# A change to a kernel

A Trainium2 kernel in raw Bass. Each change is traced through the code before it is run; then its result is given, and at the end why.

## The inputs

From the reference program:

~~~python
D_MODEL = 1024
BATCH = 1
SEQ = 128
DEPTH = 1
DEC_BATCH = 1
DEC_SEQ = 1024
PAST_LEN = 128
GRID_W = 64
CONV_WIDTH = D_MODEL // 2
MLSTM_HEADS = 4
MLSTM_DH = (D_MODEL // 2) // MLSTM_HEADS
MLSTM_W = MLSTM_HEADS * MLSTM_DH
MLSTM_CHUNK = 64
N_DIRS = 2
IN_COLS = 3 * CONV_WIDTH + 4 * MLSTM_W + 2 * N_DIRS * MLSTM_HEADS
PEER_HEADS = 8
PEER_DQ = 256
PEER_NKEYS = 128
PEER_N = PEER_NKEYS * PEER_NKEYS
PEER_TOPK = 16
PEER_BLOCK = 128
EPS = 1e-6
kernel_name = 'hymba_shortconv_bimlstm_peer_dit_step'
_drawn_inputs = setup_inputs
def setup_inputs(seed: int = 0) -> dict:
    key = jax.random.key(seed)
    ks = jax.random.split(key, 24)
    nrm = jax.random.normal
    D = D_MODEL
    f = jnp.float32
    return {
        'x_prompt': nrm(ks[0], (BATCH, SEQ, D), f),
        'x_sample': nrm(ks[1], (DEC_BATCH, DEC_SEQ, D), f),
        'state_C': 0.5 * nrm(ks[2], (DEC_BATCH, DEPTH, N_DIRS, MLSTM_HEADS, MLSTM_DH, MLSTM_DH), f),
        'state_n': 0.5 * nrm(ks[3], (DEC_BATCH, DEPTH, N_DIRS, MLSTM_HEADS, MLSTM_DH), f),
        'state_m': nrm(ks[4], (DEC_BATCH, DEPTH, N_DIRS, MLSTM_HEADS), f),
        'c': nrm(ks[5], (DEC_BATCH, D), f),
        'c_ctx': nrm(ks[6], (D,), f),
        'w_ada': 0.5 * D ** -0.5 * nrm(ks[7], (DEPTH, D, 6 * D), f),
        'b_ada': 0.01 * nrm(ks[8], (DEPTH, 6 * D), f),
        'g_norm1': 1.0 + 0.01 * nrm(ks[9], (DEPTH, D), f),
        'w_in': D ** -0.5 * nrm(ks[10], (DEPTH, D, IN_COLS), f),
        'b_igate': 0.1 * nrm(ks[11], (DEPTH, N_DIRS, MLSTM_HEADS), f),
        'b_fgate': 3.0 + 0.1 * nrm(ks[12], (DEPTH, N_DIRS, MLSTM_HEADS), f),
        'conv_w': 3.0 ** -0.5 * nrm(ks[13], (DEPTH, 3, CONV_WIDTH), f),
        'conv_b': 0.01 * nrm(ks[14], (DEPTH, CONV_WIDTH), f),
        'g_mlstm': 1.0 + 0.01 * nrm(ks[15], (DEPTH, MLSTM_HEADS, MLSTM_DH), f),
        'w_out': D ** -0.5 * nrm(ks[16], (DEPTH, D, D), f),
        'g_norm2': 1.0 + 0.01 * nrm(ks[17], (DEPTH, D), f),
        'peer_wq': D ** -0.5 * nrm(ks[18], (DEPTH, D, PEER_HEADS * PEER_DQ), f),
        'peer_k1': (PEER_DQ // 2) ** -0.5 * nrm(ks[19], (DEPTH, PEER_NKEYS, PEER_DQ // 2), f),
        'peer_k2': (PEER_DQ // 2) ** -0.5 * nrm(ks[20], (DEPTH, PEER_NKEYS, PEER_DQ // 2), f),
        'peer_u': D ** -0.5 * nrm(ks[21], (DEPTH, PEER_N, D), f),
        'peer_v': 0.3 * nrm(ks[22], (DEPTH, PEER_N, D), f),
        'g_final': 1.0 + 0.01 * nrm(ks[23], (D,), f),
    }
def setup_inputs(seed=0):
    import zlib
    import numpy as np
    out = dict(_drawn_inputs(seed))
    spreads = {}
    factors = {'state_C': 33.956,
     'state_n': 51.495,
     'state_m': 22.08,
     'g_norm1': 2.841,
     'conv_b': 44.738,
     'g_mlstm': 64.0,
     'g_norm2': 60.64,
     'g_final': 32.042}
    for name, (base, spread) in spreads.items():
        noise = np.random.default_rng([zlib.crc32(name.encode()), seed]).standard_normal(out[name].shape)
        drawn = base * np.exp(spread * noise) if base else spread * noise
        out[name] = __import__('jax').numpy.asarray(drawn.astype(out[name].dtype))
    for name, factor in factors.items():
        out[name] = (out[name] * factor).astype(out[name].dtype)
    return out
~~~

## The kernel

This version passes the check below. Parts that the changes do not touch are left out, as marked.

~~~python
from contextlib import ExitStack
import concourse.bass as bass
from concourse import mybir
ALU = mybir.AluOpType
ACT = mybir.ActivationFunctionType
F32 = mybir.dt.float32
U32 = mybir.dt.uint32
X = mybir.AxisListType.X
P = 128
D = 1024
KC = D // P
NT = 9
TOK = NT * P
BANK = 512
# ... lines 15 to 17 left out
PH = 8
TOPK = 16
KEYS = 128
EPS = 1e-6
# ... lines 22 to 34 left out
def modulation_stage(nc, ctx, t, ident, hT, room, gates, g_in, started):
# ... lines 36 to 40 left out
    with ExitStack() as own:
        def sb(name, shape):
            return own.enter_context(nc.sbuf_tensor(name, shape, F32))
        def psum(name, shape):
            return own.enter_context(nc.psum_tensor(name, shape, F32))
        def sem(name):
            return ctx.enter_context(nc.semaphore(name))
# ... lines 48 to 50 left out
        xt, square, st = sb("xt", [P, NT, D]), sb("square", [P, D]), sb("st", [P, NT, 4])
        g1, gain, shift = sb("g1", [P, KC]), sb("gain", [P, KC, 2]), sb("shift", [P, KC, 2])
        diag = sb("rstd_diag", [P, NT, P])
# ... lines 54 to 57 left out
        x_in = t["x_in"] = [sem(f"x_in{i}") for i in range(NT)]
# ... lines 59 to 61 left out
        turned, low_evicted, high_evicted = sem("turned"), sem("low_evicted"), sem("high_evicted")
# ... lines 63 to 67 left out
        with nc.Block() as block:
# ... lines 69 to 128 left out
            def _(pe):
# ... lines 130 to 139 left out
                def turn(i):
                    pe.wait_ge(scaled, i + 1)
                    if i >= FULL:
                        pe.wait_ge(low_evicted, i - FULL + 1)
                        pe.wait_ge(high_evicted, i - FULL + 1)
                    for k in range(KC):
                        last = nc.tensor.matmul(ps[i % FULL][:, k], xt[:, i, k * P:(k + 1) * P], diag[:, i],
                                                start=True, stop=True)
                    last.then_inc(turned, 1)
# ... lines 149 to 166 left out
            def _(dve):
# ... lines 168 to 171 left out
                def scale(i):
# ... lines 173 to 221 left out
def mod_vector(t, cond, v):
    return t["mod"][cond, v * D:(v + 1) * D].partition_broadcast(P)
def context_stage(nc, ctx, t, ident, hT, gates, s, room):
    W = DH + 1
    HD = HEADS * DH
    NL = NT - 1
# ... lines 228 to 232 left out
    h2 = s["ch2"]
    with ExitStack() as own:
        def sb(name, shape, dt=F32):
            return own.enter_context(nc.sbuf_tensor(name, shape, dt))
        def psum(name, shape):
            return own.enter_context(nc.psum_tensor(name, shape, F32))
        def sem(name):
            return ctx.enter_context(nc.semaphore(name))
# ... lines 241 to 247 left out
        x1, gate1, gain, shift = (slab[:, (KC + j) * D:(KC + j + 1) * D] for j in range(4))
# ... lines 249 to 256 left out
        cat = h2T[:]
        new, tmp = sb("new", [P, 2, HEADS, W]), sb("ctx_tmp", [P, HEADS, P])
        ends, newm = sb("ends", [HEADS, 3, NT]), sb("newm", [HEADS, 2])
        den, st = sb("ctx_den", [P, 2, HEADS]), sb("ctx_st", [P, 4])
# ... lines 261 to 269 left out
        iota, neg_best = sb("ctx_iota", [P, TOPK]), sb("ctx_neg_best", [P, 1])
# ... lines 271 to 291 left out
        cat_ready, mixed, mix_read = sem("c_cat_ready"), sem("c_mixed"), sem("c_mix_read")
        meansq, rooted, normed, turned, h2T_ready = (sem(n) for n in ("c_meansq", "c_rooted", "c_normed", "c_turned",
# ... lines 294 to 297 left out
        chosen, softened = sem("c_chosen"), sem("c_softened")
        first_done, first_taken = sem("c_first_done"), sem("c_first_taken")
        state_out = sem("c_state_out")
        with nc.Block() as block:
# ... lines 302 to 337 left out
            def _(pool):
# ... lines 339 to 341 left out
                nc.gpsimd.iota(iota[:], pattern=[[1, TOPK]], base=0, channel_multiplier=0,
                               allow_small_or_imprecise_dtypes=True)
# ... lines 344 to 353 left out
            def _(pe):
# ... lines 355 to 442 left out
                def query(h):
                    pe.wait_ge(wq_in[h % 4], WQ_BASE + 16 * (h // 4) + 16)
                    if h >= 2:
                        pe.wait_ge(q_copied, h - 1)
                    for half in range(2):
                        for k in range(KC):
                            last = nc.tensor.matmul(four[:, h % 2, half * P:(half + 1) * P],
                                                    wq[:, h % 4, k, half * P:(half + 1) * P], h2T[:, k, :],
                                                    start=(k == 0), stop=(k == KC - 1))
                    last.then_inc(q_done, 1)
# ... lines 453 to 460 left out
                pe.wait_ge(mix_read, 1)
                pe.wait_ge(h2T_ready, 1)
# ... lines 463 to 473 left out
            def _(act):
# ... lines 475 to 501 left out
                nc.scalar.activation(qT[:], pp[0][:], ACT.Copy, scale=float(DH) ** -0.5).then_inc(first_taken, 1)
# ... lines 503 to 514 left out
                nc.scalar.activation(den[:, 1, :], den[:, 0, :], ACT.Sqrt).then_inc(h_rooted, 1)
                act.wait_ge(meansq, 1)
                nc.scalar.activation(st[:, 2:3], st[:, 1:2], ACT.Sqrt).then_inc(rooted, 1)
                act.wait_ge(turned, 1)
                nc.scalar.copy(h2T[:], four[:, 2:4].rearrange("p b (k n) -> p (b k) n", n=P)).then_inc(h2T_ready, 1)
# ... lines 520 to 531 left out
                def soften(h):
                    act.wait_ge(chosen, h + 1)
                    nc.scalar.activation(ex[:, h], best[:], ACT.Exp, bias=neg_best[:],
                                         accum_out=z[:, h:h + 1]).then_inc(softened, 1)
# ... lines 536 to 550 left out
            def _(dve):
# ... lines 552 to 673 left out
                nc.vector.tensor_tensor(cat[:, HEADS:], tmp[:], cp[:, OG], ALU.mult).then_inc(cat_ready, 1)
# ... lines 675 to 678 left out
                nc.vector.tensor_tensor(h2[:], four[:, 0:2].rearrange("p b n -> p (b n)"), gate1, ALU.mult)\
                    .then_inc(mix_read, 1)
# ... lines 681 to 686 left out
                nc.vector.tensor_scalar(st[:, 1:2], st[:, 0:1], 1.0 / D, EPS, ALU.mult, ALU.add).then_inc(meansq, 1)
# ... lines 688 to 693 left out
                nc.vector.tensor_tensor(h2[:], h2[:], shift, ALU.add).then_inc(normed, 1)
                for h in range(PH):
# ... lines 696 to 747 left out
                    nc.vector.tensor_scalar(expert[:, 1, hs], picked[:, 0], 2.0, 1.0, ALU.mult, ALU.add)\
                        .then_inc(chosen, 1)
# ... lines 750 to 764 left out
    before = sum(region_of(x) == r for x in BODY[:j])
# ... lines 766 to 769 left out
def mixer_stage(nc, ctx, t, ident, hT, s, cx, wo, gfin, wo_in):
    W = DH + 1
    NL = NT - 1
    BESIDE = ((17, 10, 7, 6, 9, 15), (17, 10, 7, 6, 9, 15), (16, 9, 7, 6, 9, 14), (17, 10, 7))
    GELU_HEAD = 2
    with ExitStack() as own:
        def sb(name, shape):
            return own.enter_context(nc.sbuf_tensor(name, shape, F32))
        def sem(name):
            return ctx.enter_context(nc.semaphore(name))
# ... lines 780 to 794 left out
        acc = cx["acc"]
        region = [own.enter_context(nc.psum_tensor(f"region{r}", [P, 3 * BANK], F32)) for r in range(2)]
        w_in = s["w_in"]
        RS = cx["slots"]
        PICKS = PH * TOPK
        V_PICKS = sum(map(sum, BESIDE)) - PICKS
        cx["v_done"] = V_PICKS
        c_rows_in, c_read, c_gelued = cx["rows_in"], cx["read"], sem("c_gelued")
# ... lines 803 to 823 left out
        with nc.Block() as block:
            @block.sync
            def _(sp):
# ... lines 827 to 835 left out
                for h in range(HEADS):
                    for name in BODY:
# ... lines 838 to 849 left out
                        elif name == "bg" and h == HEADS - 1:
                            sp.wait_ge(jobs_done, job_done(h, "bg"))
                            for a in range(2):
                                sp.dma_start(wo[:, :, a * BANK:(a + 1) * BANK],
                                             t["w_out"][:, :, a * BANK:(a + 1) * BANK]).then_inc(wo_in[a], 16)
                            sp.dma_start(gfin, t["g_final"].partition_broadcast(P)).then_inc(wo_in[1], 16)
# ... lines 856 to 858 left out
            def _(pool):
                for r in range(2):
                    nc.gpsimd.memset(t["junk"][:, r:r + 1], 1.0).then_inc(free[r], 1)
                nc.gpsimd.memset(vtok[:, :, DH:W], 1.0)
                pool.drain()
                for d in range(2):
                    nc.gpsimd.memset(t["junk"][:, 2 + d:3 + d], 1.0).then_inc(mixed_out[d], 16)
                for k in range(PICKS + V_PICKS):
                    if k >= RS:
                        pool.wait_ge(c_read, k - RS + 1)
# ... lines 869 to 874 left out
            def _(pe):
# ... lines 876 to 883 left out
                def body(h):
# ... lines 885 to 892 left out
                    def turn(name, src):
                        for c in range(NL):
                            last = nc.tensor.transpose(tiles(name)[:, c], src[:, c * P:(c + 1) * P], ident[:])
                        last.then_inc(jobs_done, 1)
# ... lines 897 to 954 left out
            def _(act):
                EVICT = {"q": (qT, float(DH) ** -0.5), "k": (kT, 1.0), "v": (vT, 1.0)}
                def body(h):
                    def evict(name, out, src, func=ACT.Copy, scale=1.0):
                        act.wait_ge(jobs_done, job_done(h, name))
                        nc.scalar.activation(out, src, func, scale=scale).then_inc(free[region_of(name)], 1)
                    def evict_next(name):
                        if h < HEADS - 1:
                            out, scale = EVICT[name]
# ... lines 964 to 972 left out
                    def divide(d):
                        act.wait_ge(den_ready, h * 2 + (d + 1))
                        out = num if d else hsum
                        for c in range(NL):
                            last = nc.scalar.activation(out[:, c, :], wide_at(f"num{d}", c)[:, 0:DH], ACT.Copy,
                                                        scale=den[:, 1, c:c + 1])
                        last.then_inc(free[region_of(f"num{d}")], 1)
                    def squares():
                        act.wait_ge(combined, h + 1)
                        for c in range(NL):
                            last = nc.scalar.activation(kw[:, c, :], hsum[:, c, :], ACT.Square,
                                                        accum_out=den[:, 1, c:c + 1])
# ... lines 985 to 995 left out
                    nc.scalar.activation(den[:, 1, :], den[:, 0, :], ACT.Sqrt).then_inc(rooted, 1)
                    evict_next("q")
                    evict_next("v")
                def context_gelu():
                    act.wait_ge(c_read, PICKS)
# ... lines 1001 to 1004 left out
            def _(dve):
                nc.vector.memset(acc[:], 0.0)
                nc.vector.tensor_copy(cx["v_expert"], s["cexpert"][:, 1])
                done = [0]
                def context(until):
                    for k in range(done[0], until):
# ... lines 1011 to 1020 left out
                        row = ring[:, k % RS, :]
                        if k < PICKS:
                            nc.vector.tensor_tensor_reduce(out=row, in0=row, in1=s["ch2"][:], scale=1.0, scalar=0.0,
                                                           op0=ALU.mult, op1=ALU.add,
                                                           accum_out=dot[:, k:k + 1]).then_inc(c_read, 1)
                        else:
                            nc.vector.scalar_tensor_tensor(out=acc[:], in0=row, scalar=wt[:, k - PICKS:k - PICKS + 1],
                                                           in1=acc[:], op0=ALU.mult, op1=ALU.add).then_inc(c_read, 1)
# ... lines 1029 to 1032 left out
                def body(h):
# ... lines 1034 to 1064 left out
                    def combine(d):
# ... lines 1066 to 1075 left out
                        nc.vector.reciprocal(den[:, 1, :], den[:, 0, :]).then_inc(den_ready, 1)
# ... lines 1077 to 1110 left out
                    nc.vector.tensor_scalar(den[:, 0, :], den[:, 1, :], 1.0 / DH, EPS, ALU.mult, ALU.add)\
                        .then_inc(meansq, 1)
                    dve.wait_ge(rooted, h + 1)
                    nc.vector.reciprocal(den[:, 0, :], den[:, 1, :])
# ... lines 1115 to 1125 left out
def peer_stage(nc, ctx, t, ident, room, cx, wo, gfin, wo_in):
    NL = NT - 1
    RING = 8
    DIAG = 2
    UNIT = TOPK
# ... lines 1131 to 1137 stand in the diff
    BESIDE_MIX, BESIDE_QUERY = 16, 7
    with ExitStack() as own:
        def sb(name, shape, dt=F32):
            return own.enter_context(nc.sbuf_tensor(name, shape, dt))
        def psum(name, shape):
            return own.enter_context(nc.psum_tensor(name, shape, F32))
        def sem(name):
            return ctx.enter_context(nc.semaphore(name))
        wq = sb("wq", [P, KC, PH * 2 * P])
        keys = sb("keys", [P, 2, KEYS])
        uv = room.rearrange("p (s n) -> p s n", s=RING)
        h2, h2T, x1 = sb("h2", [P, D]), sb("h2T", [P, KC, P]), sb("x1", [P, D])
        next_x, next_h = sb("next_x", [P, D]), sb("next_h", [P, D])
# ... lines 1151 to 1157 stand in the diff
        sc = qs
        val, ind = sb("val", [P, 2, TOPK]), sb("ind", [P, 2, TOPK], U32)
        work = sb("work", [P, 2 * TOPK * TOPK])
        cand, cand2 = work[:, 0:TOPK * TOPK], work[:, TOPK * TOPK:]
        sc2 = work[:, TOPK * TOPK:].rearrange("p (s k) -> p s k", s=2)
        onehot = work[:].rearrange("p (k j) -> p k j", j=TOPK)
        best, pos = sb("best", [P, TOPK]), sb("pos", [P, TOPK], U32)
        where = sb("where", [P, 2, TOPK], U32)
        picked = sb("picked", [P, 2, TOPK])
        iota = sb("iota", [P, TOPK])
        expert = sb("expert", [P, 2, TOPK], U32)
        low = sb("neg_best", [P, 1])
        ex, z, rz = sb("ex", [P, 2, TOPK]), sb("z", [P, 2]), sb("rz", [P, 2])
# ... lines 1171 to 1178 stand in the diff
        mixed, mix_read, next_meansq, next_rooted = sem("mixed"), sem("mix_read"), sem("n_meansq"), sem("n_rooted")
        normed, turned, h2T_ready, handed = sem("h2_ready"), sem("h2_turned"), sem("h2T_ready"), sem("handed")
        rows_in = [sem(f"rows_in{s}") for s in range(RING)]
        q_done, q_copied, s_done, s_copied = sem("q_done"), sem("q_copied"), sem("s_done"), sem("s_copied")
        chosen, softened = sem("chosen"), sem("softened")
        dotted, gelued, weighed = sem("dotted"), sem("gelued"), sem("weighed")
# ... lines 1185 to 1193 stand in the diff
            @block.sync
            def _(sp):
                sp.dma_start(cat, t["cat"][0]).then_inc(cat_in, 16)
                sp.dma_start(next_x[:], t["x"][1]).then_inc(x_in, 16)
                sp.dma_start(g2, t["g_norm2"].partition_broadcast(P)).then_inc(latent_in, 16)
                for vector, v in ((gate1, 2), (gain, 4), (shift, 3)):
# ... lines 1200 to 1243 stand in the diff
                            ).then_inc(rows_in[k % RING], 16)
            @block.tensor
# ... lines 1246 to 1252 stand in the diff
                            last = nc.tensor.matmul(ps_q[:, half, :], wq[:, k, (2 * c + half) * P:(2 * c + half + 1) * P],
                                                    h2T[:, k, :], start=(k == 0), stop=(k == KC - 1))
# ... lines 1255 to 1261 stand in the diff
                    last.then_inc(s_done, 1)
                def mix_quarter(n, quarter):
# ... lines 1264 to 1271 stand in the diff
                                                stop=(k == KC - 1))
# ... lines 1273 to 1281 stand in the diff
                for quarter in range(4):
                    pe.wait_ge(wo_in[quarter // 2], 16 + 16 * (quarter // 2))
                    mix_quarter(0, quarter)
                turn(0)
                pe.wait_ge(first_in, 2 * 16)
# ... lines 1287 to 1318 stand in the diff
                    act.wait_ge(s_done, i * PH + (h + 1))
                    nc.scalar.copy(sc[:], ps_s[:]).then_inc(s_copied, 1)
                def soften(i, h):
                    act.wait_ge(chosen, i * PH + (h + 1))
                    nc.scalar.activation(ex[:, h % 2], best[:], ACT.Exp, bias=low[:],
                                         accum_out=z[:, h % 2:h % 2 + 1]).then_inc(softened, 1)
                def root_next(n):
                    act.wait_ge(next_meansq, n + 1)
                    nc.scalar.activation(next_st[:, 2:3], next_st[:, 1:2], ACT.Sqrt).then_inc(next_rooted, 1)
                def evict_h2T(n):
                    act.wait_ge(turned, n + 1)
                    nc.scalar.copy(h2T[:], ps_t[:].rearrange("p (k n) -> p k n", k=KC)).then_inc(h2T_ready, 1)
                root_next(0)
                evict_h2T(0)
# ... lines 1333 to 1363 stand in the diff
                    dve.drain()
                    dve.wait_ge(s_copied, i * PH + (h + 1))
                    carry_wait(nc, t, "dve")
                    nc.vector.max(val[:, 0, 0:8], sc[:, 0])
# ... lines 1368 to 1378 left out
                def choose_sums(i, h):
                    dve.drain()
                    nc.vector.tensor_tensor(cand.rearrange("p (a b) -> p a b", a=TOPK),
# ... lines 1382 to 1388 stand in the diff
                    dve.drain()
                    nc.vector.max_index(pos[:, 0:8], best[:, 0:8], cand)
                    nc.vector.match_replace(cand2, best[:, 0:8], cand, DROPPED)
# ... lines 1392 to 1396 left out
                def choose_experts(i, h):
# ... lines 1398 to 1411 left out
                    nc.vector.scalar_tensor_tensor(out=expert[:, h % 2, :], in0=picked[:, 0], scalar=float(KEYS),
                                                   in1=picked[:, 1], op0=ALU.mult, op1=ALU.add).then_inc(chosen, 1)
                def weigh(i, h, g):
                    ks = slice(g * GROUP, (g + 1) * GROUP)
                    if g == 0:
                        dve.wait_ge(softened, i * PH + (h + 1))
                        nc.vector.reciprocal(rz[:, h % 2:h % 2 + 1], z[:, h % 2:h % 2 + 1])
# ... lines 1419 to 1423 left out
                def residual(n, gate1):
                    dve.wait_ge(mixed, n * 2 + 2)
                    nc.vector.tensor_tensor(next_h[:], mix[:], gate1, ALU.mult).then_inc(mix_read, 1)
                    dve.drain()
                    dve.wait_ge(x_in, n * 16 + 16)
                    nc.vector.tensor_tensor(next_x[:], next_x[:], next_h[:], ALU.add)
                    dve.drain()
                    nc.vector.tensor_tensor_reduce(out=next_h[:], in0=next_x[:], in1=next_x[:], scale=1.0, scalar=0.0,
                                                   op0=ALU.mult, op1=ALU.add, accum_out=next_st[:, 0:1])
                    dve.drain()
                    nc.vector.tensor_scalar(next_st[:, 1:2], next_st[:, 0:1], 1.0 / D, EPS, ALU.mult, ALU.add)\
                        .then_inc(next_meansq, 1)
                def modulate(n, gain, shift):
                    dve.wait_ge(next_rooted, n + 1)
                    nc.vector.reciprocal(next_st[:, 3:4], next_st[:, 2:3])
                    dve.drain()
                    nc.vector.scalar_tensor_tensor(out=next_h[:], in0=next_x[:], scalar=next_st[:, 3:4], in1=gain,
                                                   op0=ALU.mult, op1=ALU.mult)
                    dve.drain()
                    nc.vector.tensor_tensor(next_h[:], next_h[:], shift, ALU.add).then_inc(normed, 1)
# ... lines 1444 to 1476 stand in the diff
                CHOICE = (choose_halves, choose_sums, choose_experts)
                for step in CHOICE:
# ... lines 1479 to 1522 stand in the diff
            return ctx.enter_context(nc.sbuf_tensor(name, shape, F32))
        ident = sb("ident", [P, P])
        t["junk"], t["tock"], t["carry"] = sb("junk", [P, 8]), sb("tock", [P, 2]), sb("carry", [P, 3])
# ... lines 1526 to 1529 left out
        wo = place[:, 0:KC * D].rearrange("p (k n) -> p k n", k=KC)
        gfin = place[:, KC * D:(KC + 1) * D]
        wo_in = [ctx.enter_context(nc.semaphore(f"wo_in{a}")) for a in range(2)]
        NL = NT - 1
        t["g_in"] = ctx.enter_context(nc.semaphore("g_in"))
        with ExitStack() as early:
            def shared(name, shape, dt=F32):
                return early.enter_context(nc.sbuf_tensor(name, shape, dt))
# ... lines 1538 to 1544 stand in the diff
            with ExitStack() as both:
                gates = [both.enter_context(nc.sbuf_tensor(name, shape, F32))
                         for name, shape in (("wg", [P, KC, P]), ("gb", [P, 1]), ("m0", [HEADS, 2]))]
                modulation_stage(nc, ctx, t, ident, hT, room, gates, t["g_in"], started)
                s = {"w_in": [ctx.enter_context(nc.semaphore(f"w_in{k}")) for k in range(KINDS)]}
                for name, shape in (("w", [P, KINDS, KC, P]), ("qT", [P, NL * P]), ("kT", [P, NL * P]),
                                    ("vT", [P, NL * P]), ("neg_u", [HEADS, 2, TOK]), ("decay", [HEADS, 2, TOK]),
                                    ("cols", [P, 2, 2, NT, HEADS]), ("masks", [P, 2, P]), ("select", [HEADS, HEADS, P]),
                                    ("conv", [P, HEADS, 4]), ("gm", [P, HEADS]), ("ch2", [P, D]),
                                    ("cex", [P, PH, TOPK]), ("cz", [P, PH])):
                    s[name] = both.enter_context(nc.sbuf_tensor(name, shape, F32))
                s["cexpert"] = both.enter_context(nc.sbuf_tensor("cexpert", [P, 2, PH * TOPK], U32))
                context_stage(nc, ctx, t, ident, hT, gates, s, room)
                cx["acc"] = early.enter_context(nc.psum_tensor("acc", [P, D], F32))
                mixer_stage(nc, ctx, t, ident, hT, s, cx, wo, gfin, wo_in)
            peer_stage(nc, ctx, t, ident, room, cx, wo, gfin, wo_in)
def layouts(i):
# ... lines 1562 to 1568 left out
    out = {
        "x": np.concatenate([a["x_prompt"].reshape(1, P, D), a["x_sample"].reshape(NT - 1, P, D)]),
# ... lines 1571 to 1581 left out
        "w_out": a["w_out"][0].reshape(KC, P, D).transpose(1, 0, 2),
        "wq": a["peer_wq"][0].reshape(KC, P, PH * 2 * P).transpose(1, 0, 2),
# ... lines 1584 to 1604 left out
~~~

## The check

Each version is built for the chip and then run in the instruction-level simulator with its race detector on. The run must end, and the outputs must be finite and agree with the reference within bounds. A version can fail by a data race, a semaphore race, a deadlock, NaN or inf, wrong values, a read of memory that it has not written, or a refusal by the build. The simulator fills memory that was never written with NaN and refuses most reads of bytes that still belong to an earlier tile.

## Change 1, to the kernel above

~~~diff
--- before.py
+++ after.py
@@ -1131,7 +1131,7 @@
     GROUP = 2
     GROUPS = UNIT // GROUP
     CHOOSE_AFTER, SOFTEN_AFTER = (2, 3, 4), 5
-    TAKE_AFTER = 3
+    SUMS_AT, SQUARES_AT, ROOT_AFTER, NORM_AT, TAKE_AT = (0, 1), (0, 5), 6, (0, 7), (2, 1)
     MIX_UNITS, MIX_AFTER = (1, 2, 3, 4), 5
     NEXT_UNIT, RESIDUAL_AFTER, MODULATE_AFTER = 5, 5, 7
     TURN_UNIT, TURN_AFTER = 6, 3
@@ -1151,7 +1151,7 @@
         cat = next_h[:].rearrange("p (k n) -> p k n", k=KC)
         gate1, gain, shift = sb("gate1", [P, D]), sb("gain2", [P, D]), sb("shift2", [P, D])
         gate2 = sb("gate2", [P, D])
-        g2, c_gate2, c_x1 = cx["last"]
+        g2 = cx["g2"]
         c_ring, c_rows_in, c_read, c_wt = cx["ring"], cx["rows_in"], cx["read"], cx["wt"]
         PICKS, C_SLOTS = PH * TOPK, cx["slots"]
         qs = sb("qs", [P, 2, P])
@@ -1171,8 +1171,9 @@
         dot, gelu, wt = sb("dot", [P, 2, TOPK]), sb("gelu", [P, 2, TOPK]), sb("wt", [P, 2, TOPK])
         diag = sb("diag", [P, DIAG, P])
         st, next_st = sb("p_st", [P, 4]), sb("next_st", [P, 4])
-        acc, ps_q, ps_s = cx["acc"], psum("ps_q", [P, 2, P]), psum("ps_s", [P, 2, KEYS])
-        mix, ps_t = psum("mix", [P, 2 * BANK]), psum("ps_t", [P, 2 * BANK])
+        acc, ps_q, ps_s = [psum("acc0", [P, D]), cx["acc"]], psum("ps_q", [P, 2, P]), psum("ps_s", [P, 2, KEYS])
+        mix = psum("mix", [P, 2 * BANK])
+        ps_t = mix
         first_in, fixed_in = sem("first_in"), sem("fixed_in")
         latent_in = sem("latent_in")
         x_in, cat_in, gate2_in = sem("next_x_in"), sem("cat_in"), sem("gate2_in")
@@ -1185,9 +1186,7 @@
         diagonal, summed = sem("diagonal"), sem("summed")
         acc_read = sem("acc_read")
         p_meansq, p_rooted, y_ready, y_out = sem("p_meansq"), sem("p_rooted"), sem("y_ready"), sem("y_out")
-        carried = sem("p_carried")
-        c_last_in, c_meansq, c_rooted = sem("c_last_in"), sem("c_f_meansq"), sem("c_f_rooted")
-        c_y_ready, c_y_out = sem("c_y_ready"), sem("c_y_out")
+        c_x1_in, copied = sem("c_x1_in"), sem("h2_copied")
         U_T = PH * UNIT
         G_T = PH * GROUPS
         with nc.Block() as block:
@@ -1200,44 +1199,44 @@
                     sp.dma_start(vector[:], mod_vector(t, 1, v)).then_inc(latent_in, 16)
                 sp.dma_start(wq[:, :, 0:2 * P], t["wq"][:, :, 0:2 * P]).then_inc(first_in, 16)
                 sp.dma_start(keys[:], t["keys"]).then_inc(first_in, 16)
-                sp.dma_start(gate2[:], mod_vector(t, 1, 5)).then_inc(gate2_in, 16)
-                sp.dma_start(c_x1, t["x1c"]).then_inc(c_last_in, 16)
-                sp.dma_start(c_gate2, mod_vector(t, 0, 5)).then_inc(c_last_in, 16)
+                sp.dma_start(gate2[:], mod_vector(t, 0, 5)).then_inc(gate2_in, 16)
+                sp.dma_start(x1[:], t["x1c"]).then_inc(c_x1_in, 16)
                 sp.dma_start(wq[:, :, 2 * P:], t["wq"][:, :, 2 * P:]).then_inc(fixed_in, 16)
-                sp.wait_ge(c_y_ready, 1)
-                sp.dma_start(t["y"][0], c_x1).then_inc(c_y_out, 16)
-                with sp.Fori(0, NL) as i:
-                    after = (i + 2) * (NL - 1) // NL
-                    sp.wait_ge(handed, i + 1)
-                    sp.dma_start(next_x[:], t["x"][after + 1]).then_inc(x_in, 16)
-                    sp.wait_ge(turned, i + 1)
-                    sp.dma_start(cat, t["cat"][after]).then_inc(cat_in, 16)
+                for i in range(NL):
+                    if i + 1 < NL:
+                        sp.wait_ge(turned, i + 1)
+                        sp.wait_ge(copied, i + 1)
+                        sp.dma_start(cat, t["cat"][i + 1]).then_inc(cat_in, 16)
+                    if i == 0:
+                        sp.wait_ge(acc_read, 1)
+                        sp.dma_start(gate2[:], mod_vector(t, 1, 5)).then_inc(gate2_in, 16)
                     sp.wait_ge(y_ready, i + 1)
-                    sp.dma_start(t["y"][i + 1], x1[:]).then_inc(y_out, 16)
-                sp.wait_ge(y_out, 16 + 16 * NL)
-                sp.wait_ge(c_y_out, 16)
+                    sp.dma_start(t["y"][i], x1[:]).then_inc(y_out, 16)
+                    if i + 1 < NL:
+                        sp.wait_ge(handed, i + 1)
+                        sp.dma_start(next_x[:], t["x"][i + 2]).then_inc(x_in, 16)
+                sp.wait_ge(y_ready, NL + 1)
+                sp.dma_start(t["y"][NL], x1[:]).then_inc(y_out, 16)
+                sp.wait_ge(y_out, 16 * NT)
             @block.gpsimd
             def _(pool):
                 nc.gpsimd.iota(iota[:], pattern=[[1, TOPK]], base=0, channel_multiplier=0,
                                allow_small_or_imprecise_dtypes=True)
-                nc.gpsimd.memset(t["junk"][:, 0:1], 0.0).then_inc(carried, 1)
-                nc.gpsimd.memset(t["junk"][:, 1:2], 0.0).then_inc(summed, RING)
-                pool.drain()
-                nc.gpsimd.memset(t["junk"][:, 2:3], 0.0).then_inc(y_out, 16)
                 for k in range(PICKS + cx["v_done"], 2 * PICKS):
                     pool.wait_ge(c_read, k - C_SLOTS + 1)
                     nc.gpsimd.indirect_dma_start(
                         out=c_ring[:, k % C_SLOTS, :], out_offset=None, in_=t["uv_rows"],
                         in_offset=bass.IndirectOffsetOnAxis(ap=cx["v_expert"][:, k - PICKS:k - PICKS + 1], axis=0),
                     ).then_inc(c_rows_in[k % C_SLOTS], 16)
-                pool.wait_ge(c_y_out, 16)
-                with pool.Fori(0, NL) as i:
+                for i in range(NL):
                     for h in range(PH):
+                        pool.wait_ge(chosen, i * PH + h + 1)
                         for k in range(UNIT):
-                            if k % GROUP == 0:
-                                pool.wait_ge(chosen, i * PH + (h + 1))
-                                pool.wait_ge(summed, i * U_T + (h * UNIT + k + GROUP))
-                                pool.sem_inc(carried, 1)
+                            row = i * U_T + h * UNIT + k
+                            if row == 2:
+                                pool.wait_ge(c_read, 2 * PICKS)
+                            if row >= RING:
+                                pool.wait_ge(summed, row - RING + 1)
                             nc.gpsimd.indirect_dma_start(
                                 out=uv[:, k % RING, :], out_offset=None, in_=t["uv"],
                                 in_offset=bass.IndirectOffsetOnAxis(ap=expert[:, h % 2, k:k + 1], axis=0),
@@ -1246,7 +1245,7 @@
             def _(pe):
                 def query(i, h):
                     if h in (0, PH):
-                        pe.wait_ge(h2T_ready, i + (1 if h == 0 else 2))
+                        pe.wait_ge(h2T_ready, i + h // PH + 1)
                     c = h % PH
                     for half in range(2):
                         for k in range(KC):
@@ -1255,7 +1254,7 @@
                     last.then_inc(q_done, 1)
                 def score(i, h):
                     pe.wait_ge(q_copied, i * PH + (h + 1))
-                    if not isinstance(i, int):
+                    if i or h:
                         pe.wait_ge(s_copied, i * PH + h)
                     for half in range(2):
                         last = nc.tensor.matmul(ps_s[:, half, :], qs[:, half, :], keys[:, half, :], start=True, stop=True)
@@ -1264,8 +1263,8 @@
                     a, part = divmod(quarter, 2)
                     if quarter == 0:
                         pe.wait_ge(cat_in, n * 16 + 16)
-                        if not isinstance(n, int):
-                            pe.wait_ge(mix_read, n)
+                        if n:
+                            pe.wait_ge(h2T_ready, n)
                     for k in range(part * KC // 2, (part + 1) * KC // 2):
                         last = nc.tensor.matmul(mix[:, a * BANK:(a + 1) * BANK], cat[:, k, :],
                                                 wo[:, k, a * BANK:(a + 1) * BANK], start=(k == 0),
@@ -1273,9 +1272,8 @@
                     if part:
                         last.then_inc(mixed, 1)
                 def turn(n):
+                    pe.wait_ge(mix_read, n + 1)
                     pe.wait_ge(normed, n + 1)
-                    if not isinstance(n, int):
-                        pe.wait_ge(h2T_ready, n)
                     for k in range(KC):
                         last = nc.tensor.transpose(ps_t[:, k * P:(k + 1) * P], next_h[:, k * P:(k + 1) * P], ident[:])
                     last.then_inc(turned, 1)
@@ -1287,32 +1285,35 @@
                 query(0, 0)
                 score(0, 0)
                 pe.wait_ge(fixed_in, 16)
-                with pe.Fori(0, NL) as i:
+                for i in range(NL):
                     for h in range(PH):
-                        query(i, h + 1)
-                        if h == 0:
-                            pe.wait_ge(acc_read, i + 1)
+                        following = h + 1 < PH or i + 1 < NL
+                        if following:
+                            query(i, h + 1)
+                        if h == 0 and i:
+                            pe.wait_ge(acc_read, i)
                         for k in range(UNIT):
-                            pe.wait_ge(rows_in[k % RING], i * (16 * PH * UNIT // RING)
-                                       + 16 * (h * (UNIT // RING) + k // RING + 1))
-                            pe.wait_ge(diagonal, i * U_T + (h * UNIT + k + 1))
+                            row = i * U_T + h * UNIT + k
+                            pe.wait_ge(rows_in[k % RING], 16 * (row // RING + 1))
+                            pe.wait_ge(diagonal, row + 1)
                             for a in range(2):
-                                last = nc.tensor.matmul(acc[:, a * BANK:(a + 1) * BANK], diag[:, k % DIAG, :],
+                                last = nc.tensor.matmul(acc[i % 2][:, a * BANK:(a + 1) * BANK], diag[:, k % DIAG, :],
                                                         uv[:, k % RING, D + a * BANK:D + (a + 1) * BANK],
                                                         start=(h == 0 and k == 0),
                                                         stop=(h == PH - 1 and k == UNIT - 1))
                             last.then_inc(summed, 1)
-                            if k == GROUP - 1:
+                            if k == GROUP - 1 and following:
                                 score(i, h + 1)
-                            if h in MIX_UNITS and k == (MIX_AFTER + 1) * GROUP - 1:
-                                mix_quarter(i + 1, MIX_UNITS.index(h))
-                            if h == TURN_UNIT and k == (TURN_AFTER + 1) * GROUP - 1:
-                                turn(i + 1)
+                            if i + 1 < NL:
+                                if h in MIX_UNITS and k == (MIX_AFTER + 1) * GROUP - 1:
+                                    mix_quarter(i + 1, MIX_UNITS.index(h))
+                                if h == TURN_UNIT and k == (TURN_AFTER + 1) * GROUP - 1:
+                                    turn(i + 1)
             @block.scalar
             def _(act):
                 def query(i, h):
                     act.wait_ge(q_done, i * PH + (h + 1))
-                    if h or not isinstance(i, int):
+                    if i or h:
                         act.wait_ge(chosen, i * PH + h)
                     nc.scalar.copy(qs[:], ps_q[:]).then_inc(q_copied, 1)
                 def scores(i, h):
@@ -1333,31 +1334,38 @@
                 query(0, 0)
                 scores(0, 0)
                 soften(0, 0)
-                act.wait_ge(c_meansq, 1)
-                nc.scalar.activation(st[:, 2:3], st[:, 1:2], ACT.Sqrt).then_inc(c_rooted, 1)
-                with act.Fori(0, NL) as i:
+                def root_last(n):
+                    act.wait_ge(p_meansq, n + 1)
+                    nc.scalar.activation(st[:, 2:3], st[:, 1:2], ACT.Sqrt).then_inc(p_rooted, 1)
+                for i in range(NL):
                     for h in range(PH):
+                        following = h + 1 < PH or i + 1 < NL
                         for g in range(GROUPS):
                             ks = slice(g * GROUP, (g + 1) * GROUP)
                             act.wait_ge(dotted, i * G_T + (h * GROUPS + g + 1))
                             nc.scalar.activation(gelu[:, h % 2, ks], dot[:, h % 2, ks], ACT.Gelu).then_inc(gelued, 1)
                             act.wait_ge(weighed, i * G_T + (h * GROUPS + g + 1))
                             for k in range(g * GROUP, (g + 1) * GROUP):
-                                act.wait_ge(summed, i * U_T + (h * UNIT + k + 1 + RING - DIAG))
+                                row = i * U_T + h * UNIT + k
+                                if row >= DIAG:
+                                    act.wait_ge(summed, row - DIAG + 1)
                                 nc.scalar.activation(diag[:, k % DIAG, :], ident[:], ACT.Copy,
                                                      scale=wt[:, h % 2, k:k + 1]).then_inc(diagonal, 1)
-                            if g == 0:
-                                query(i, h + 1)
-                            if g == 1:
-                                scores(i, h + 1)
-                            if g == SOFTEN_AFTER:
-                                soften(i, h + 1)
-                            if h == NEXT_UNIT and g == RESIDUAL_AFTER + 1:
-                                root_next(i + 1)
-                            if h == TURN_UNIT and g == TURN_AFTER + 1:
-                                evict_h2T(i + 1)
-                    act.wait_ge(p_meansq, i + 1)
-                    nc.scalar.activation(st[:, 2:3], st[:, 1:2], ACT.Sqrt).then_inc(p_rooted, 1)
+                            if following:
+                                if g == 0:
+                                    query(i, h + 1)
+                                if g == 1:
+                                    scores(i, h + 1)
+                                if g == SOFTEN_AFTER:
+                                    soften(i, h + 1)
+                            if h == 0 and g == ROOT_AFTER:
+                                root_last(i)
+                            if i + 1 < NL:
+                                if h == NEXT_UNIT and g == RESIDUAL_AFTER + 1:
+                                    root_next(i + 1)
+                                if h == TURN_UNIT and g == TURN_AFTER + 1:
+                                    evict_h2T(i + 1)
+                root_last(NL)
             @block.vector
             def _(dve):
                 def choose_halves(i, h):
@@ -1382,7 +1390,7 @@
                                             val[:, 0, :].unsqueeze(2).to_broadcast([P, TOPK, TOPK]),
                                             val[:, 1, :].unsqueeze(1).to_broadcast([P, TOPK, TOPK]), ALU.add)
                     dve.drain()
-                    if not (isinstance(i, int) and h == 0):
+                    if i or h:
                         dve.wait_ge(softened, i * PH + h)
                         carry_wait(nc, t, "dve")
                     nc.vector.max(best[:, 0:8], cand)
@@ -1444,33 +1452,38 @@
                 def context(first, until):
                     for k in range(first, until):
                         dve.wait_ge(c_rows_in[k % C_SLOTS], 16 * (k // C_SLOTS + 1))
-                        nc.vector.scalar_tensor_tensor(out=acc[:], in0=c_ring[:, k % C_SLOTS, :],
+                        nc.vector.scalar_tensor_tensor(out=acc[1][:], in0=c_ring[:, k % C_SLOTS, :],
                                                        scalar=c_wt[:, k - PICKS:k - PICKS + 1],
-                                                       in1=acc[:], op0=ALU.mult, op1=ALU.add).then_inc(c_read, 1)
+                                                       in1=acc[1][:], op0=ALU.mult, op1=ALU.add).then_inc(c_read, 1)
                         dve.drain()
-                def context_end():
-                    dve.wait_ge(c_last_in, 32)
-                    nc.vector.tensor_tensor(c_gate2, acc[:], c_gate2, ALU.mult).then_inc(acc_read, 1)
-                    dve.drain()
-                    nc.vector.tensor_tensor(c_x1, c_x1, c_gate2, ALU.add)
-                    dve.drain()
-                    nc.vector.tensor_tensor_reduce(out=c_gate2, in0=c_x1, in1=c_x1, scale=1.0, scalar=0.0,
-                                                   op0=ALU.mult, op1=ALU.add, accum_out=st[:, 0:1])
+                def finish_sums(n):
+                    if n:
+                        dve.wait_ge(summed, n * U_T)
+                    else:
+                        dve.wait_ge(c_x1_in, 16)
+                    if n < 2:
+                        dve.wait_ge(gate2_in, 16 * n + 16)
+                    sums = acc[(n + 1) % 2]
+                    nc.vector.tensor_tensor(sums[:], sums[:], gate2[:], ALU.mult)
+                    dve.drain()
+                    nc.vector.tensor_tensor(x1[:], x1[:], sums[:], ALU.add)
+                def finish_squares(n):
+                    dve.drain()
+                    nc.vector.tensor_tensor_reduce(out=acc[(n + 1) % 2][:], in0=x1[:], in1=x1[:], scale=1.0, scalar=0.0,
+                                                   op0=ALU.mult, op1=ALU.add, accum_out=st[:, 0:1]).then_inc(acc_read, 1)
                     dve.drain()
                     nc.vector.tensor_scalar(st[:, 1:2], st[:, 0:1], 1.0 / D, EPS, ALU.mult, ALU.add)\
-                        .then_inc(c_meansq, 1)
-                    dve.wait_ge(c_rooted, 1)
+                        .then_inc(p_meansq, 1)
+                def finish_norm(n):
+                    dve.wait_ge(p_rooted, n + 1)
                     nc.vector.reciprocal(st[:, 3:4], st[:, 2:3])
                     dve.drain()
-                    nc.vector.scalar_tensor_tensor(out=c_x1, in0=c_x1, scalar=st[:, 3:4], in1=gfin, op0=ALU.mult,
-                                                   op1=ALU.mult).then_inc(c_y_ready, 1)
-                    dve.drain()
+                    nc.vector.scalar_tensor_tensor(out=x1[:], in0=x1[:], scalar=st[:, 3:4], in1=gfin,
+                                                   op0=ALU.mult, op1=ALU.mult).then_inc(y_ready, 1)
                 begun = PICKS + cx["v_done"]
-                dve.wait_ge(y_out, 16)
                 context(begun, begun + BESIDE_MIX)
                 dve.wait_ge(latent_in, 4 * 16)
                 nc.vector.scalar_tensor_tensor(out=gain[:], in0=gain[:], scalar=1.0, in1=g2, op0=ALU.add, op1=ALU.mult)
-                dve.wait_ge(gate2_in, 16)
                 residual(0, gate1[:])
                 modulate(0, gain[:], shift[:])
                 context(begun + BESIDE_MIX, begun + BESIDE_MIX + BESIDE_QUERY)
@@ -1479,44 +1492,39 @@
                     step(0, 0)
                 dve.drain()
                 context(begun + BESIDE_MIX + BESIDE_QUERY, 2 * PICKS)
-                context_end()
-                with dve.Fori(0, NL) as i:
-                    nc.vector.tensor_copy(h2[:], next_h[:])
+                for i in range(NL):
+                    nc.vector.tensor_copy(h2[:], next_h[:]).then_inc(copied, 1)
                     dve.drain()
                     for h in range(PH):
+                        following = h + 1 < PH or i + 1 < NL
                         for g in range(GROUPS):
                             for k in range(g * GROUP, (g + 1) * GROUP):
-                                dve.wait_ge(rows_in[k % RING], i * (16 * PH * UNIT // RING)
-                                            + 16 * (h * (UNIT // RING) + k // RING + 1))
+                                row = i * U_T + h * UNIT + k
+                                dve.wait_ge(rows_in[k % RING], 16 * (row // RING + 1))
                                 last = nc.vector.tensor_tensor_reduce(
                                     out=uv[:, k % RING, 0:D], in0=uv[:, k % RING, 0:D], in1=h2[:], scale=1.0,
                                     scalar=0.0, op0=ALU.mult, op1=ALU.add, accum_out=dot[:, h % 2, k:k + 1])
                             last.then_inc(dotted, 1)
                             weigh(i, h, g)
-                            if g in CHOOSE_AFTER:
+                            if g in CHOOSE_AFTER and following:
                                 CHOICE[CHOOSE_AFTER.index(g)](i, h + 1)
-                            if h == 0 and g == TAKE_AFTER:
-                                dve.wait_ge(y_out, i * 16 + 16)
+                            if (h, g) == SUMS_AT:
+                                finish_sums(i)
+                            if (h, g) == SQUARES_AT:
+                                finish_squares(i)
+                            if (h, g) == NORM_AT:
+                                finish_norm(i)
+                            if (h, g) == TAKE_AT:
+                                dve.wait_ge(y_out, 16 * i + 16)
                                 nc.vector.tensor_copy(x1[:], next_x[:]).then_inc(handed, 1)
-                            if h == NEXT_UNIT and g == RESIDUAL_AFTER:
-                                residual(i + 1, gate1[:])
-                            if h == NEXT_UNIT and g == MODULATE_AFTER:
-                                modulate(i + 1, gain[:], shift[:])
-                    dve.wait_ge(summed, i * U_T + (U_T + RING))
-                    nc.vector.tensor_tensor(acc[:], acc[:], gate2[:], ALU.mult)
-                    dve.drain()
-                    nc.vector.tensor_tensor(x1[:], x1[:], acc[:], ALU.add).then_inc(acc_read, 1)
-                    dve.drain()
-                    nc.vector.tensor_tensor_reduce(out=h2[:], in0=x1[:], in1=x1[:], scale=1.0, scalar=0.0,
-                                                   op0=ALU.mult, op1=ALU.add, accum_out=st[:, 0:1])
-                    dve.drain()
-                    nc.vector.tensor_scalar(st[:, 1:2], st[:, 0:1], 1.0 / D, EPS, ALU.mult, ALU.add)\
-                        .then_inc(p_meansq, 1)
-                    dve.wait_ge(p_rooted, i + 1)
-                    nc.vector.reciprocal(st[:, 3:4], st[:, 2:3])
-                    dve.drain()
-                    nc.vector.scalar_tensor_tensor(out=x1[:], in0=x1[:], scalar=st[:, 3:4], in1=gfin,
-                                                   op0=ALU.mult, op1=ALU.mult).then_inc(y_ready, 1)
+                            if i + 1 < NL and h == NEXT_UNIT:
+                                if g == RESIDUAL_AFTER:
+                                    residual(i + 1, gate1[:])
+                                if g == MODULATE_AFTER:
+                                    modulate(i + 1, gain[:], shift[:])
+                finish_sums(NL)
+                finish_squares(NL)
+                finish_norm(NL)
 def build(nc, t):
     with ExitStack() as ctx:
         def sb(name, shape):
@@ -1538,7 +1546,7 @@
             room = shared("room", [P, 16 * D])[:]
             rows = room.rearrange("p (r n) -> p r n", n=D)
             cx = {"ring": rows[:, 4:10], "slots": 6, "spare": [rows[:, r] for r in (0, 1, 2, 3, 10, 11, 12)],
-                 "last": [rows[:, r] for r in (12, 13, 14)], "v_expert": rows[:, 15, 0:P].bitcast(U32),
+                 "g2": rows[:, 12], "v_expert": rows[:, 15, 0:P].bitcast(U32),
                  "wt": rows[:, 15, P:2 * P],
                  "rows_in": [ctx.enter_context(nc.semaphore(f"c_rows_in{j}")) for j in range(6)],
                  "read": ctx.enter_context(nc.semaphore("c_read"))}
~~~

### Trace

1. Hunks in order.
- Constants: `SUMS_AT (0,1)`, `SQUARES_AT (0,5)`, `ROOT_AFTER 6`, `NORM_AT (0,7)`, `TAKE_AT (2,1)`.
- `c_gate2`, `c_x1` go; `g2` stays row 12 of `room`.
- PSUM: `acc` becomes `[acc0, cx["acc"]]`; `ps_t` aliases `mix`.
- Semaphores: `carried` and the `c_*` ending set go; `c_x1_in`, `copied` arrive.
- SP: unrolled; `gate2` loaded twice; `x1c` loaded into `x1`; nine `y` stores from `x1`.
- Pool: pre-increments of `summed` and `y_out` and `pool.drain()` go; new waits on `c_read` and `summed`.
- PE: waits in `mix_quarter` and `turn` swapped; `acc[i % 2]`; last tile trimmed.
- ACT: `root_last`; new `diag` wait.
- DVE: `finish_sums`, `finish_squares`, `finish_norm` move into the next tile; `dve.wait_ge(y_out, 16)` goes.

2. PSUM space. `acc0` 2 banks, `cx["acc"]` 2, `ps_q` and `ps_s` 1 KiB each (at most one bank each), `mix` 2: 8 banks, the same total as before with `ps_t` separate. `tensor_tensor(sums, sums, gate2)` has one PSUM input, fp32 output. `finish_squares` reads SBUF and writes fp32 PSUM. All legal for DVE.

3. `uv` against the context ring. `room` holds 16 rows of D; with RING 8, slot s is rows 2s and 2s+1. `c_ring` is rows 4 to 9 (slots 2 to 4), `g2` row 12 (slot 6), `v_expert` and `wt` row 15 (slot 7). The old guard was `pool.wait_ge(c_y_out, 16)`. Slots 0 and 1 (rows 0 to 3) are now written after `chosen` 1; nothing printed in this stage reads them. At row 2, `c_read >= 256` holds the queue until the last context op, which is the last reader of the ring and of `c_wt`. `g2` is read by an earlier DVE op, followed by the drains of `residual`. `v_expert` is read by gathers whose `c_rows_in` DVE waited on before raising `c_read`. Closed by the row 2 wait.

4. Ring reuse. `summed` now starts at 0. Row 8 waits `summed >= 1`, the matmul of row 0; row 1023 waits 1016, reachable since the total is 1024. Is the DVE access to `uv[:, slot, 0:D]` covered? `summed` row r follows `diagonal` r+1, `weighed`, and so the dot of that group. `rows_in[slot]`: row 8 is issued only after row 0 was consumed, so one DMA per semaphore is in flight. ACT `diag`: row 2 waits `summed >= 1` for slot 0. Correct.

5. `mix` as `ps_t`. Order on the two banks for n: `mix_quarter(n)` writes, `residual(n)` waits `mixed >= 2n+2` and raises `mix_read`, `turn(n)` waits `mix_read >= n+1`, `evict_h2T(n)` waits `turned >= n+1` and raises `h2T_ready`, `mix_quarter(n+1, 0)` waits `h2T_ready >= n+1`. For n=1 quarter 0 waits 1, given by `evict_h2T(0)`. Quarters 0 and 2 open banks 0 and 1 with `start=(k == 0)`, so bits left by the transposes do not matter. The chain is complete.

6. Accumulators. PE tile i writes `acc[i % 2]`; `finish_*(n)` uses `acc[(n+1) % 2]`, so n=0 takes `acc[1]` (context), n=1 takes `acc[0]` (PE tile 0), n=8 takes `acc[1]` (PE tile 7). `finish_sums(1)` waits `summed >= 128`, `finish_sums(8)` 1024. PE tile 1 waits `acc_read >= 1`, raised by `finish_squares(0)`, the last DVE access to `acc[1]`. Tile 7 waits 7, from `finish_squares(6)`, on `acc[1]`. `start=(h == 0 and k == 0)` on each bank; the Trainium skill, PSUM — Partial Sum Buffer, states that such a first matmul clears the bits of its bank and overwrites. While DVE works on one pair of banks PE writes the other pair.

7. `x1` life. Load `x1c` gives `c_x1_in` 16, waited in `finish_sums(0)`. `finish_norm(i)` raises `y_ready` i+1, SP stores `y[i]`, TAKE at (2,1) waits `y_out >= 16i+16`, with one store in flight at a time, then copies `next_x`. In tile i that is token tile i+1 after `residual(i)`; `finish_sums(i+1)` adds PE tile i and `y[i+1]` receives it. Tile 7 takes tile 8, stored as `y[8]`; final wait 16·9 = 144. Indices agree. The printed `x1c` writer is left out; it was read at the same SP position before.

8. Removed `dve.wait_ge(y_out, 16)`. It ordered pool's `iota` write before DVE's read in `choose_experts(0, 0)`, through memsets after `pool.drain()`. What orders it now? The `iota` instruction has no increment and no drain. The candidate path is `iota`, then pool's indirect DMAs, then `c_rows_in`, waited by DVE in `context(begun, ...)`. Numbers: BESIDE sums 64+64+61+34 = 223, `v_done` 95, `begun` 223. The first context call waits `c_rows_in[223 % 6]` at 16·38, from a DMA issued on pool after `iota` in this stage. Does a later DMA's completion imply that `iota` has landed? The Trainium skill, GPSIMD Engine Reference, warns that consecutive Pool instructions are no barrier between cores: a core starts the next instruction while others may still write. Descriptor generation runs on a pair of cores, while `iota` writes from all eight. So DMA completion does not prove the `iota` write finished. The readers of `iota` (lines 1398 to 1411) are left out, but the printed `sb("iota")` has no other purpose than the choice steps, and the removed wait stood there with the drain. No printed line orders the write before a DVE read. DVE waiting on `c_read` edges does not help: those run DVE to pool.

9. `gate2` reload. SP waits `acc_read >= 1`, raised by `finish_squares(0)`, which starts with `dve.drain()` after the read in `finish_sums(0)`. `finish_sums(1)` waits `gate2_in >= 32`; the first load was consumed at 16 before the second is issued. Closed.

10. `cat` aliases `next_h`. The load for i+1 waits `turned >= i+1` and `copied >= i+1`, covering both readers. `residual(i+1)` writes after `mixed`. `next_x` reload waits `handed >= i+1`; `residual(i+1)` waits `x_in >= 16(i+2)`. Sound.

11. Same-engine DVE neighbours. `finish_sums` ends without a drain; `finish_squares` begins with one. `finish_norm(i-1)` reads `st`, and drains lie before the next write. TAKE reads `next_x` after drains in `residual`. The `h2` copy at tile start overwrites `h2` read by the previous tile's last dots: `weigh(i, 7, 7)` lies between, and its waits on `gelued` (lines 1419 to 1423) are left out; formerly the epilogue drains covered this. In tile 0 `context` ends with a drain. `modulate`'s `next_h` write precedes drains in the choice steps.

12. Deadlock check. ACT `root_last(i)` at (0,6) needs `p_meansq` i+1 from (0,5); DVE (0,7) needs `p_rooted`; ACT reaches it after `weighed` for g=6, which DVE gives earlier. SP order cat, gate2, y, next_x: y at (0,7), `handed` at (2,1), `cat_in` needed by PE at h=1 and issued first. `finish_sums(i)` at (0,1) needs the previous tile's sums, for i = 0 the `x1c` load instead, and for i < 2 also the `gate2` load. Trimmed counts (`following`) match on PE, ACT and DVE: h=7 of tile 7 skips all three. No cycle appears.

13. Weighing. Slots, banks, counts and indices close. The open item is step 8: the pool `iota` write lost both its drain and the semaphore edge to DVE, and only a path through later DMAs remains, which does not order an engine write. It is met early, in `choose_experts(0, 0)`. The `h2` overwrite in step 11 is a lesser candidate of the same kind. The forecast is a data race, with a real chance that the DMA path is accepted and the version passes.

Verdict before the run: it fails with a data race (chance of passing: 42 in 100).

### Result

The version failed with a data race.

~~~text
RaceCondition: Single-core race (core 0)
READ(iota) without proper synchronization with prior op WRITE(iota) which is Pool instruction #246, but this READ is only synchronized with Pool instructions through #245.
Prior Instruction I-5416 :  PL Iota out=[dt.float32@iota_set:[[16, 128], [1, 16]]] pattern=[[1, 16]] base=0 channel_multiplier=0 
Current Instruction I-19524 : DVE TensorTensor out=[dt.float32@work_set:[[512, 128], [1, 512]]] in=[dt.float32@iota_set:[[16, 128], [0, 32], [1, 16]], dt.uint32@where_set:[[32, 128], [1, 32], [0, 16]]] op=AluOpType.is_equal 
~~~

## Trying a fix

Step 8 found this fault: the message's WRITE(iota), Pool instruction #246, is the peer stage's nc.gpsimd.iota, the READ is the is_equal comparison on DVE, and that read is synchronized only through #245. The removed dve.wait_ge(y_out, 16) and its drained Pool increment supplied the missing edge.

~~~diff
--- before.py
+++ after.py
@@ -1187,5 +1187,5 @@
         acc_read = sem("acc_read")
         p_meansq, p_rooted, y_ready, y_out = sem("p_meansq"), sem("p_rooted"), sem("y_ready"), sem("y_out")
-        c_x1_in, copied = sem("c_x1_in"), sem("h2_copied")
+        c_x1_in, copied, iota_ready = sem("c_x1_in"), sem("h2_copied"), sem("p_iota_ready")
         U_T = PH * UNIT
         G_T = PH * GROUPS
@@ -1222,5 +1222,5 @@
             def _(pool):
                 nc.gpsimd.iota(iota[:], pattern=[[1, TOPK]], base=0, channel_multiplier=0,
-                               allow_small_or_imprecise_dtypes=True)
+                               allow_small_or_imprecise_dtypes=True).then_inc(iota_ready, 1)
                 for k in range(PICKS + cx["v_done"], 2 * PICKS):
                     pool.wait_ge(c_read, k - C_SLOTS + 1)
@@ -1482,4 +1482,5 @@
                                                    op0=ALU.mult, op1=ALU.mult).then_inc(y_ready, 1)
                 begun = PICKS + cx["v_done"]
+                dve.wait_ge(iota_ready, 1)
                 context(begun, begun + BESIDE_MIX)
                 dve.wait_ge(latent_in, 4 * 16)
~~~

The increment sits on the iota instruction, so it fires at its completion, and DVE waits for it before any context or choice step. Pool waits for nothing before iota, so no cycle arises. One more semaphore is still fewer than the change removed, and y_out keeps its count of 144. The main risk is a second fault behind the first, such as the h2 overwrite of step 11, but the other chains close on recount, so passing is likely. Chance of passing: 83 in 100.

The patched version passed the check.

The run confirms that one completion edge from `iota` to DVE removes the race, and that no second fault shows behind it. The patch cures the fault; the patched version was not run on a chip. All of the change is kept. The wait stands before `context(begun, begun + BESIDE_MIX)`, which does not read `iota`, so it gives up that possible overlap, as the removed wait did.

## Why change 1 failed

The rule that decides the case is that the completion of a later DMA does not stand for the completion of an earlier Pool compute instruction, with no drain and no wait for it between. The run with the message bears it out, and the Trainium skill, GPSIMD Engine Reference, asks for a wait on the producer's own completion semaphore. Before the change, `pool.drain()` and the one memset behind it, which raised `y_out`, gave DVE that order.

On a chip, 16 + 7 = 23 gathers are awaited before the choice steps, and whether stale bytes would be read is not settled.

The trace in hindsight. Step 8 decided it by the right cause, and its numbers recount: 223, 95, 223 and 16·38. One detail there is false: "memsets after `pool.drain()`". One memset followed the drain, the one on `t["junk"][:, 2:3]` raising `y_out`; the other two preceded it.

Step 8 inferred the reader of `iota` from left-out lines, and the message confirms a DVE read. The doubt in step 13, that the DMA path might be accepted, is settled: it is not.

Step 11's second candidate, the `h2` overwrite, rested on left-out lines of `weigh`. The patched version keeps the overwrite and passed, so the checker does not object to it; that alone does not settle the order on a chip. Step 7 rested on the unseen writer of `x1c`.

To carry over. When a change removes a drain or a pre-increment with its wait on another engine, list every earlier write that the edge also ordered, such as a Pool `iota`. A wait on a DMA issued later from the Pool queue, with no drain and no wait for the write between, does not replace an increment on the writer itself or one on an instruction behind a drain.
